# A change to a kernel

A Trainium2 kernel in Tile for eight cores. Each change is traced through the code before it is run; then its result is given, and at the end why.

## The inputs

From the reference program:

~~~python
D_MODEL = 1024
BATCH = 1
SEQ = 256
DEPTH = 2
HEAD_DIM = 64
N_MIXERS = 2
MOBA_HEADS = 16
MOBA_BLOCK = 256
MOBA_TOPK = 3
MOBA_Q_CHUNK = 32
DIL_GROUPS = ((128, 1), (512, 4), (2048, 16))
DIL_HEADS_PER_GROUP = 4
DIL_HEADS = DIL_HEADS_PER_GROUP * len(DIL_GROUPS)
DIL_BLOCK = 128
D_FF = 4 * D_MODEL
ROPE_THETA = 10000.0
LN_EPS = 1e-5
DEEPNORM_ALPHA = (2.0 * DEPTH) ** 0.25
DEEPNORM_BETA = (8.0 * DEPTH) ** -0.25
N_LAYERS_A = (DEPTH + N_MIXERS - 1) // N_MIXERS
N_LAYERS_B = DEPTH // N_MIXERS
kernel_name = "hybrid_moba_dilated_sqrelu_deepnorm"
_drawn_inputs = setup_float32
def setup_float32(seed: int = 0) -> dict:
    key = jax.random.key(0)
    ks = jax.random.split(key, 12)
    f32 = jnp.float32
    moba_w = MOBA_HEADS * HEAD_DIM
    dil_w = DIL_HEADS * HEAD_DIM
    x = jax.random.normal(ks[0], (BATCH, SEQ, D_MODEL), f32)
    moba_w_qkv = jax.random.normal(ks[1], (N_LAYERS_A, D_MODEL, 3 * moba_w), f32) * D_MODEL ** -0.5
    moba_w_o = jax.random.normal(ks[2], (N_LAYERS_A, moba_w, D_MODEL), f32) * (moba_w ** -0.5 * DEEPNORM_BETA)
    dil_w_qkv = jax.random.normal(ks[3], (N_LAYERS_B, D_MODEL, 3 * dil_w), f32) * D_MODEL ** -0.5
    dil_w_o = jax.random.normal(ks[4], (N_LAYERS_B, dil_w, D_MODEL), f32) * (dil_w ** -0.5 * DEEPNORM_BETA)
    mlp_w_in = jax.random.normal(ks[5], (DEPTH, D_MODEL, D_FF), f32) * D_MODEL ** -0.5
    mlp_w_out = jax.random.normal(ks[6], (DEPTH, D_FF, D_MODEL), f32) * (D_FF ** -0.5 * DEEPNORM_BETA)
    ln_mix_g = 1.0 + 0.02 * jax.random.normal(ks[7], (DEPTH, D_MODEL), f32)
    ln_mix_b = 0.02 * jax.random.normal(ks[8], (DEPTH, D_MODEL), f32)
    ln_mlp_g = 1.0 + 0.02 * jax.random.normal(ks[9], (DEPTH, D_MODEL), f32)
    ln_mlp_b = 0.02 * jax.random.normal(ks[10], (DEPTH, D_MODEL), f32)
    return {"x": x, "moba_w_qkv": moba_w_qkv, "moba_w_o": moba_w_o,
            "dil_w_qkv": dil_w_qkv, "dil_w_o": dil_w_o,
            "mlp_w_in": mlp_w_in, "mlp_w_out": mlp_w_out,
            "ln_mix_g": ln_mix_g, "ln_mix_b": ln_mix_b,
            "ln_mlp_g": ln_mlp_g, "ln_mlp_b": ln_mlp_b}
def setup_float32(seed=0):
    import zlib
    import numpy as np
    out = dict(_drawn_inputs(seed))
    spreads = {}
    factors = {}
    for name, (base, spread) in spreads.items():
        noise = np.random.default_rng([zlib.crc32(name.encode()), seed]).standard_normal(out[name].shape)
        drawn = base * np.exp(spread * noise) if base else spread * noise
        out[name] = __import__('jax').numpy.asarray(drawn.astype(out[name].dtype))
    for name, factor in factors.items():
        out[name] = (out[name] * factor).astype(out[name].dtype)
    return out
def setup_inputs():
    return {k: jnp.asarray(v).astype(jnp.bfloat16) for k, v in setup_float32(0).items()}
~~~

## The kernel

This version passes the check below.

~~~python
import numpy as np
import ml_dtypes
import concourse.bass as bass
from concourse import mybir
BF = mybir.dt.bfloat16
F32 = mybir.dt.float32
ACT = mybir.ActivationFunctionType
ALU = mybir.AluOpType
AX = mybir.AxisListType
ALPHA = float((2.0 * 2) ** 0.25)
EPS = 1e-5
NEG = -1.0e30
D = 1024
def input_shard_spec():
    m = ("core_a", "core_b", "hbm")
    return {
        "mlp_w_in": (None, None, m),
        "mlp_w_out": (None, m, None),
    }
def _tables():
    inv = 1.0 / (10000.0 ** (np.arange(0, 64, 2, dtype=np.float32) / 64))
    ang = np.arange(256, dtype=np.float32)[:, None] * inv[None, :]
    cos, sin = np.cos(ang).T, np.sin(ang).T
    c128 = np.tile(cos, (4, 1))
    s128 = np.concatenate([-sin, sin, -sin, sin], 0)
    ident = np.eye(128)
    perm = np.zeros((128, 128))
    for m in range(128):
        perm[m ^ 32, m] = 1.0
    qi, ki = np.arange(128)[:, None], np.arange(128)[None, :]
    tri = np.where(ki <= qi, 0.0, NEG)
    tabs = np.concatenate([ident, perm, tri, c128, s128], 1).astype(ml_dtypes.bfloat16)
    mb = np.zeros((2, 128, 3, 256), np.float32)
    for half in range(2):
        qa = 128 * half + np.arange(128).reshape(16, 8).T.reshape(128, 1)
        ka = np.arange(256).reshape(2, 16, 8).transpose(2, 0, 1).reshape(1, 256)
        d = qa - ka
        mb[half, :, 0] = np.where((d >= 0) & (d <= 128), 0, NEG)
        mb[half, :, 1] = np.where((d >= 0) & (d % 4 == 0), 0, NEG)
        mb[half, :, 2] = np.where((d >= 0) & (d % 16 == 0), 0, NEG)
    mb = mb[:, :, [0, 2, 1], :].astype(ml_dtypes.bfloat16)
    p = np.arange(128)
    blk = np.where(p[:, None] % 32 == p[None, :] % 32, 1.0 / D, 0.0).astype(np.float32)
    sel = np.where(np.arange(4)[:, None] == p[None, :] // 32, 1.0, 0.0).astype(ml_dtypes.bfloat16)
    return tabs, mb, blk, sel
def kernel(tc, ins, outs):
    nc = tc.nc
    out = outs[0]
    x = ins["x"]
    PE, DV, SC, SP = nc.tensor, nc.vector, nc.scalar, nc.sync
    tabs_np, mb_np, blk_np, sel_np = _tables()
    tabs_d = nc.inline_tensor(tabs_np, name="tabs")
    mb_d = nc.inline_tensor(mb_np, name="maskb")
    blk_d = nc.inline_tensor(blk_np, name="blk")
    sel_d = nc.inline_tensor(sel_np, name="sel")
    ET = mybir.EngineType
    with (
        tc.sbuf_pool(name="sb", bufs=1) as sb,
        tc.psum_pool(name="ps", bufs=1) as pp,
        tc.manual_schedule(engines={ET.PE, ET.DVE, ET.Activation, ET.SP}),
    ):
        uid = [0]
        def T(shape, dt=BF, name=None):
            uid[0] += 1
            return sb.tile(shape, dt, name=f"{name or 't'}{uid[0]}")
        def PS(bank, shape, dt=F32, name="p"):
            uid[0] += 1
            return pp.tile(shape, dt, name=f"{name}{uid[0]}", offset=2048 * bank)
        def gate(later, earlier):
            tc.add_manual_dep(
                later.ins, earlier.ins.name,
                mybir.DependencyInfo(mybir.DependencyClass.Sync, mybir.DependencyReason.DATA),
                reason="pace the load behind an exchange",
            )
        zero = T([128, 512], BF, "zero")
        DV.memset(zero[:], 0.0)
        scratch = PS(7, [128, 512])
        def warm(n, cols=512):
            for _ in range(n):
                PE.matmul(scratch[:, 0:cols], lhsT=zero[:, 0:128], rhs=zero[:, 0:cols], start=True, stop=True)
        tabs = T([128, 896], BF, "tabs")
        xs = T([128, 2, D], BF, "x")
        SP.dma_start(out=xs[:, 0, :], in_=x[0, 0:128, :])
        SC.dma_start(out=tabs[:, 0:128], in_=tabs_d[:, 0:128])
        SC.dma_start(out=xs[:, 1, :], in_=x[0, 128:256, :])
        pid = SP.partition_id()
        SC.preload_act_table_set("natural_log_exp_and_others")
        ident, tri = tabs[:, 0:128], tabs[:, 256:384]
        perm_t = T([128, 128], BF, "perm")
        perm = perm_t[:]
        cosT, sinT = tabs[:, 384:640], tabs[:, 640:896]
        wqkv = ins["moba_w_qkv"][0].rearrange("(k p) f -> p k f", p=128)
        wA = []
        for t in (1, 0, 2):
            w = T([128, 8, 128], BF, "wA")
            for ks in ([slice(0, 4), slice(4, 8)] if t == 0 else [slice(0, 8)]):
                SP.dma_start(out=w[:, ks, :], in_=wqkv[:, ks, bass.ds(pid * 128 + 1024 * t, 128)])
            if t == 0:
                SP.dma_start(out=tabs[:, 256:896], in_=tabs_d[:, 256:896])
            wA.append(w)
        wk, wq, wv = wA
        hx = T([128, 256], BF, "hx")
        SP.dma_start(
            out=hx[:],
            in_=x[0].rearrange("(t s) (c j) -> s c t j", s=8, c=4)[bass.ds(pid, 1)].rearrange("s c t j -> (s c) t j"),
        )
        sel = T([128, 128], BF, "sel")
        pc = T([128, 4, 2, 256], BF, "pc")
        nc.gpsimd.memset(sel[:], 0.0)
        nc.gpsimd.memset(pc[:], 0.0)
        nc.gpsimd.dma_start(out=sel[0:4, :], in_=sel_d[:, :])
        for i, nm in enumerate(("ln_mix_g", "ln_mix_b", "ln_mlp_g", "ln_mlp_b")):
            nc.gpsimd.dma_start(out=pc[0:4, i, :, :], in_=ins[nm].rearrange("l (c j) -> c l j", c=4))
        blk = T([128, 128], F32, "blk")
        woA = T([128, 8, D], BF, "woA")
        wo_v = ins["moba_w_o"][0].rearrange("(k p) f -> p k f", p=128)
        for i in range(4):
            SP.dma_start(out=woA[:, 2 * i:2 * i + 2, :], in_=wo_v[:, 2 * i:2 * i + 2, :])
        win = [T([128, 8, 512], BF, "win") for _ in range(2)]
        wout = [T([128, 4, D], BF, "wout") for _ in range(2)]
        def load_win(l, after, fs=(0, 1)):
            v = ins["mlp_w_in"][l].rearrange("(k p) f -> p k f", p=128)
            for f in fs:
                for i in range(2):
                    sl = slice(f + 4 * i, f + 4 * i + 3, 2)
                    d = SP.dma_start(out=win[l][:, sl, :], in_=v[:, sl, :])
                    gate(d, after)
        def load_wout(l, after, lo=0, hi=4):
            v = ins["mlp_w_out"][l].rearrange("(k p) f -> p k f", p=128)
            for i in range(lo, hi):
                d = SP.dma_start(out=wout[l][:, i, :], in_=v[:, i, :])
                gate(d, after)
        hi64 = (pid // 2) * 64
        half = pid % 2
        dqkv = ins["dil_w_qkv"][0].rearrange("(k p) f -> p k f", p=128)
        wB = T([128, 8, 9, 64], BF, "wB")
        WORD = [(1, 0), (1, 1), (0, 0), (0, 1), (1, 2), (0, 2), (2, 0), (2, 1), (2, 2)]
        def load_wB(lo, hi, after):
            for pos in range(lo, hi):
                t, g = WORD[pos]
                d = SP.dma_start(out=wB[:, :, pos, :], in_=dqkv[:, :, bass.ds(hi64 + 768 * t + 256 * g, 64)])
                gate(d, after)
        mb = T([128, 768], BF, "mb")
        woB1 = T([128, 4, D], BF, "woB1")
        woB2 = T([64, 4, D], BF, "woB2")
        dwo = ins["dil_w_o"][0].rearrange("(g h d) f -> g d h f", g=3, h=4)
        def load_B(after):
            SP.dma_start(
                out=mb[:],
                in_=mb_d[:, :, :, :].rearrange("h q g k -> h q (g k)")[bass.ds(half, 1)].rearrange("h q k -> (h q) k"),
            )
            SP.dma_start(out=woB1[0:64, :, :], in_=dwo[0])
            SP.dma_start(out=woB1[64:128, :, :], in_=dwo[1])
            SP.dma_start(out=woB2[:], in_=dwo[2])
        oA_s, oA_r = T([128, 8, 32], BF, "oAs"), T([128, 8, 32], BF, "oAr")
        oB_s, oB_r = T([128, 8, 2, 16], BF, "oBs"), T([128, 2, 8, 16], BF, "oBr")
        hT_s = [[T([128, 4, 32], BF, "hTs") for _ in range(2)] for _ in range(3)]
        hT_r = [[T([128, 2, 8, 32], BF, "hTr") for _ in range(4)] for _ in range(3)]
        pt_s = [[T([128, 8, 64], BF, "pts") for _ in range(4)] for _ in range(2)]
        pt_r = [[T([128, 8, 64], BF, "ptr") for _ in range(4)] for _ in range(2)]
        y_s, y_r = T([128, 256], BF, "ys"), T([128, 8, 256], BF, "yr")
        rT_s = [T([128, 32], BF, "rTs") for _ in range(3)]
        rT_r = [T([128, 8, 32], BF, "rTr") for _ in range(3)]
        shared = [oA_r, oB_r, y_r] + sum(hT_r, []) + sum(pt_r, []) + rT_r
        NS = 26
        G = [list(range(8))]
        with tc.collective(replica_groups=G, shared_outs=[t[:] for t in shared], sems=NS) as cc:
            sem_i = [0]
            def xch(dst, src, pat):
                dst, src = (t[:] if not isinstance(t, bass.AP) else t for t in (dst, src))
                s = cc.sems[sem_i[0]]
                sem_i[0] += 1
                kw = dict(rearrange=pat) if pat.split("->")[0].count("S") else dict(repeat=pat)
                inc = cc.remote_dma_broadcast_einops(dst, src, remote_sem=s, **kw)
                cc.wait_inc(s, inc, acquire=[dst])
            warm(5)
            gbc = T([128, 3, 8, 32], BF, "gbc")
            DV.memset(gbc[:], 0.0)
            kqs = T([128, 1], F32, "kqs")
            DV.memset(kqs[0:64, :], 1.0)
            DV.memset(kqs[64:128, :], 0.125)
            sTx = [T([128, 4, 32], BF, "sTx") for _ in range(3)]
            for n in range(3):
                DV.memset(sTx[n][:], 0.0)
            epst = T([128, 1], F32, "eps")
            DV.memset(epst[:], EPS)
            ones = T([128, 128], BF, "ones")
            DV.memset(ones[:], 1.0)
            xT = T([128, 8, 256], BF, "xT")
            for t in range(2):
                for i, cp in enumerate((SC.copy, DV.tensor_copy)):
                    p = PS(2 * t + i, [128, 4, 128], BF)
                    for k in range(4):
                        PE.transpose(p[:, k, :], xs[:, t, 512 * i + 128 * k:512 * i + 128 * k + 128], ident)
                    cp(xT[:, 4 * i:4 * i + 4, 128 * t:128 * t + 128], p[:])
            warm(1)
            pv_ = lambda ap: ap.rearrange("p (a b f) -> p a b f", b=2, f=32)
            for b_ in range(2):
                DV.tensor_copy(pv_(perm)[:, :, b_, :], pv_(ident)[:, :, 1 - b_, :])
            def proj(p, w):
                for k in range(8):
                    PE.matmul(p[:], lhsT=w[:, k, :], rhs=xT[:, k, :], start=(k == 0), stop=(k == 7))
            pK, pQ = PS(4, [128, 256]), PS(5, [128, 256])
            pKp, pQp = PS(6, [128, 256]), PS(0, [128, 256])
            rawk, rawq = T([128, 256], BF, "rawk"), T([128, 256], BF, "rawq")
            qr = T([128, 256], BF, "qr")
            proj(pK, wk)
            SC.copy(rawk[:], pK[:])
            warm(1)
            proj(pQ, wq)
            SC.activation(rawq[:], pQ[:], ACT.Copy, scale=0.125)
            PE.matmul(pKp[:], lhsT=perm, rhs=rawk[:], start=True, stop=True)
            tri3 = T([128, 384], BF, "tri3")
            DV.memset(tri3[:, 128:256], 0.0)
            DV.tensor_copy(tri3[:, 0:128], tri)
            DV.tensor_copy(tri3[:, 256:384], tri)
            SA = [[PS(2 + 2 * t + h, [128, 128 + 128 * t]) for h in range(2)] for t in range(2)]
            PE.matmul(pQp[:], lhsT=perm, rhs=rawq[:], start=True, stop=True)
            for t in range(2):
                for h in range(2):
                    PE.matmul(SA[t][h][:], lhsT=ident, rhs=tri3[:, 128 * t:128 + 256 * t], start=True, stop=False)
            def rot(dst, raw, pp_, cos, sin, t=None):
                rows, n = raw.shape[0], raw.shape[1]
                t1, t2 = T([rows, n], BF, "t1"), T([rows, n], BF, "t2")
                DV.tensor_mul(t1[:], raw, cos)
                DV.tensor_mul(t2[:], pp_, sin)
                if dst is not None:
                    DV.tensor_add(dst, t1[:], t2[:])
                return t1, t2
            kparts = rot(None, rawk[:], pKp[:], cosT, sinT)
            rot(qr[:], rawq[:], pQp[:], cosT, sinT)
            warm(2)
            for t in range(2):
                for h in range(2):
                    r0 = 64 * h
                    for i, kp in enumerate(kparts):
                        PE.matmul(SA[t][h][:], lhsT=qr[r0:r0 + 64, 128 * t:128 * t + 128], rhs=kp[r0:r0 + 64, 0:128 + 128 * t], start=False, stop=(i == 1), tile_position=(r0, 0))
            vA = T([128, 2, 128], BF, "vA")
            pV = PS(1, [128, 2, 128])
            for t in range(2):
                for k in range(8):
                    PE.matmul(pV[:, t, :], lhsT=xT[:, k, 128 * t:128 * t + 128], rhs=wv[:, k, :], start=(k == 0), stop=(k == 7))
            nm = T([128, 2, 2], F32, "nm")
            P_ = T([128, 2, 384], BF, "P")
            for t, (a, b) in enumerate(((0, 128), (128, 384))):
                for h in range(2):
                    DV.tensor_reduce(nm[:, h, t:t + 1], SA[t][h][:], axis=AX.X, op=ALU.max, negate=True)
                    SC.activation(P_[:, h, a:b], SA[t][h][:], ACT.Exp, bias=nm[:, h, t:t + 1])
            SC.copy(vA[:], pV[:])
            PTp = [PS(6, [128, 2, 128], BF), PS(0, [128, 2, 128], BF), PS(1, [128, 2, 128], BF)]
            PT = T([128, 6, 128], BF, "PT")
            Zp, Op = [PS(2, [128, 128]), PS(4, [128, 128])], [PS(3, [128, 128]), PS(5, [128, 128])]
            for h in range(2):
                PE.transpose(PTp[0][:, h, :], P_[:, h, 0:128], ident)
            DV.tensor_copy(PT[:, 0:2, :], PTp[0][:])
            warm(1)
            for h in range(2):
                for j in range(2):
                    PE.transpose(PTp[1 + h][:, j, :], P_[:, h, 128 + 128 * j:256 + 128 * j], ident)
                DV.tensor_copy(PT[:, 2 + 2 * h:4 + 2 * h, :], PTp[1 + h][:])
            par = T([128, 4, 2, 256], BF, "par")
            rZ = T([128, 256], F32, "rZ")
            oA_v = oA_s[:].rearrange("p s (h i) -> p h i s", h=2)
            for t in range(2):
                for dst, is_z in ((Zp[t], True), (Op[t], False)):
                    for h in range(2):
                        r0 = 64 * h
                        for j in range(t + 1):
                            blk_i = h if t == 0 else 2 + 2 * h + j
                            lt = ones[:, 0:64] if is_z else vA[:, j, r0:r0 + 64]
                            PE.matmul(dst[r0:r0 + 64, :], lhsT=lt, rhs=PT[:, blk_i, :], start=(j == 0), stop=(j == t), tile_position=(0, r0))
                cs = slice(128 * t, 128 * t + 128)
                SC.activation(rZ[:, cs], Zp[t][:], ACT.Ln)
                SC.activation(rZ[:, cs], rZ[:, cs], ACT.Exp, scale=-1.0)
                lastA = DV.tensor_mul(
                    oA_v[:, t], Op[t][:].rearrange("p (i s) -> p i s", s=8), rZ[:, cs].rearrange("p (i s) -> p i s", s=8)
                )
            xch(oA_r, oA_s, "R p S f -> S p R f")
            for i in range(4):
                p = PS((6, 0, 1, 2)[i], [128, 512])
                PE.matmul(p[:], lhsT=sel[:], rhs=pc[:, i, :, :].rearrange("c l j -> c (l j)"), start=True, stop=True)
                SC.copy(par[:, i, :, :].rearrange("p l j -> p (l j)"), p[:])
            LN_ID = ((0, 0), (1, 0), (0, 1))
            gp = PS(4, [128, 3, 2, 2, 4])
            for n, (kind, li) in enumerate(LN_ID):
                for q in range(2):
                    for f in range(2):
                        PE.matmul(gp[:, n, q, f, :], lhsT=pc[:, 2 * kind + q, li, 128 * f:128 * f + 128], rhs=ident[:, 0:4], start=True, stop=True)
            warm(3)
            load_win(0, lastA)
            aI = T([128, 2, 128], BF, "aI")
            a_hi = float(np.float32(ALPHA).astype(ml_dtypes.bfloat16))
            DV.tensor_scalar_mul(aI[:, 0, :], ident, a_hi)
            DV.tensor_scalar_mul(aI[:, 1, :], ident, ALPHA - a_hi)
            col = T([128, 32], F32, "col")
            DV.tensor_reduce(col[:], ident.rearrange("p (c t) -> p t c", c=4), axis=AX.X, op=ALU.add)
            for c in range(4):
                DV.tensor_scalar_mul(blk[:, 32 * c:32 * c + 32], col[:], 1.0 / D)
            half_v = DV.partition_id() % 2
            half_s = SC.partition_id() % 2
            cosB, sinB = T([128, 256], BF, "cB"), T([128, 256], BF, "sB")
            cosq, sinq = T([128, 128], BF, "cq"), T([128, 128], BF, "sq")
            for d, s_ in ((cosB, cosT), (sinB, sinT)):
                DV.tensor_copy(d[:].rearrange("p (r t) -> p r t", r=8), s_.rearrange("p (t r) -> p r t", r=8))
            for d, s_ in ((cosq, cosT), (sinq, sinT)):
                DV.tensor_copy(d[:].rearrange("p (r i) -> p r i", r=8), s_[:, bass.ds(half_v * 128, 128)].rearrange("p (i r) -> p r i", r=8))
            for n in range(3):
                DV.tensor_copy(gbc[:, n, :, 0:2].rearrange("p (c f) q -> p c f q", f=2), gp[:, n].rearrange("p q f c -> p c f q"))
            ecol, emat = T([128, 1], BF, "ecol"), T([128, 128], BF, "emat")
            DV.tensor_add(ecol[:], ident[:, 2:3], ident[:, 3:4])
            DV.tensor_copy(emat[:], ecol[:].to_broadcast([128, 128]))
            def residual(zs, hprev):
                for f in range(2):
                    for i in range(2):
                        PE.matmul(zs[f][:], lhsT=aI[:, i, :], rhs=hprev[:, 128 * f:128 * f + 128], start=(i == 0), stop=False)
            def stats_mm(p, st):
                for f in range(2):
                    PE.matmul(p[:], lhsT=blk[:], rhs=st[:, f, :], start=(f == 0), stop=(f == 1))
            def ln_out(zs, st_bank, li, kind, eps_ap, dst):
                st = T([128, 2, 2], F32, "st")
                junk = T([128, 2, 128], BF, "junk")
                p = PS(st_bank, [128, 2])
                for f in range(2):
                    DV.tensor_reduce(st[:, f, 0:1], zs[f][:], axis=AX.X, op=ALU.add)
                    SC.activation(junk[:, f, :], zs[f][:], ACT.Square, accum_out=st[:, f, 1:2])
                stats_mm(p, st)
                nv, lnv, rs = T([128, 1], F32, "nv"), T([128, 1], F32, "lnv"), T([128, 1], F32, "rs")
                DV.tensor_scalar(nv[:], p[:, 0:1], p[:, 0:1], p[:, 1:2], ALU.mult, ALU.subtract)
                SC.activation(lnv[:], nv[:], ACT.Ln, bias=eps_ap, scale=-1.0)
                SC.activation(rs[:], lnv[:], ACT.Exp, scale=-0.5)
                t1 = T([128, 2, 128], F32, "lt1")
                g, b = par[:, 2 * kind, li, :], par[:, 2 * kind + 1, li, :]
                for f in range(2):
                    DV.scalar_tensor_tensor(t1[:, f, :], zs[f][:], p[:, 0:1], g[:, 128 * f:128 * f + 128], ALU.subtract, ALU.mult)
                for f in range(2):
                    fs = slice(128 * f, 128 * f + 128)
                    DV.scalar_tensor_tensor(dst[:, fs], t1[:, f, :], rs[:], b[:, fs], ALU.mult, ALU.add)
            class Fold:
                def __init__(self, n, zs, st_bank, t_banks, eps_ap):
                    self.n, self.zs, self.st_bank = n, zs, st_bank
                    kind, li = LN_ID[n]
                    self.g, self.b = par[:, 2 * kind, li, :], par[:, 2 * kind + 1, li, :]
                    st = T([128, 2, 2], F32, "st")
                    junk = T([128, 2, 128], BF, "junk")
                    zg = T([128, 256], BF, "zg")
                    tp = [PS(b_, [128, 128], BF) for b_ in t_banks]
                    def S(f):
                        DV.tensor_reduce(st[:, f, 0:1], zs[f][:], axis=AX.X, op=ALU.add)
                    def Q(f):
                        SC.activation(junk[:, f, :], zs[f][:], ACT.Square, accum_out=st[:, f, 1:2])
                    def Z(f):
                        fs = slice(128 * f, 128 * f + 128)
                        DV.tensor_mul(zg[:, fs], zs[f][:], self.g[:, fs])
                        PE.transpose(tp[f][:], zg[:, fs], ident)
                    def send(f):
                        e = (SC.copy if f == 0 else DV.tensor_copy)(hT_s[n][f][:].rearrange("p c t -> p (c t)"), tp[f][:])
                        for cp in range(2):
                            xch(hT_r[n][2 * f + cp], hT_s[n][f][:, 2 * cp:2 * cp + 2, :], "R p c t -> S p c R t")
                        return e
                    self.st, self.eps_ap = st, eps_ap
                    def first():
                        Z(0)
                        S(0)
                        Q(0)
                        send(0)
                    def second():
                        Z(1)
                        S(1)
                        Q(1)
                        self.sent = send(1)
                    def both():
                        Z(0)
                        Q(0)
                        Z(1)
                        send(0)
                        S(1)
                        S(0)
                        Q(1)
                        self.sent = send(1)
                    self.first, self.second, self.both = first, second, both
                def scalars(self, want_rs):
                    n = self.n
                    p = PS(self.st_bank, [128, 2])
                    stats_mm(p, self.st)
                    nv, lnv, nm_, rs = (T([128, 1], F32, "lnsc") for _ in range(4))
                    DV.tensor_scalar(nv[:], p[:, 0:1], p[:, 0:1], p[:, 1:2], ALU.mult, ALU.subtract)
                    DV.tensor_scalar_mul(nm_[:], p[:, 0:1], -1.0)
                    DV.tensor_copy(sTx[n][:, :, 0], nm_[:].to_broadcast([128, 4]))
                    SC.activation(lnv[:], nv[:], ACT.Ln, bias=self.eps_ap, scale=-1.0)
                    SC.activation(sTx[n][:, :, 1], lnv[:].to_broadcast([128, 4]), ACT.Exp, scale=0.5)
                    SC.activation(rs[:], lnv[:], ACT.Exp, scale=-0.5)
                    if want_rs:
                        SC.activation(sTx[n][:, :, 2], lnv[:].to_broadcast([128, 4]), ACT.Exp, scale=-0.5)
                        DV.tensor_sub(sTx[n][:, :, 3], rs[:].to_broadcast([128, 4]), sTx[n][:, :, 2])
                    self.nv, self.nm, self.rs = nv, nm_, rs
                def rows(self, bank):
                    n = self.n
                    p = PS(bank, [128, 32])
                    PE.matmul(p[:], lhsT=sTx[n][0:32].rearrange("t c q -> t (c q)"), rhs=ident[0:32, 0:32], start=True, stop=True)
                    e = DV.tensor_copy(rT_s[n][:], p[:])
                    xch(rT_r[n], rT_s[n], "R p t -> S p R t")
                    return e
                def centred(self):
                    self.t1 = T([128, 256], F32, "ct")
                    for f in range(2):
                        fs = slice(128 * f, 128 * f + 128)
                        DV.scalar_tensor_tensor(self.t1[:, fs], self.zs[f][:], self.nm[:], self.g[:, fs], ALU.add, ALU.mult)
                def h(self, dt):
                    h = T([128, 256], dt, "h")
                    DV.scalar_tensor_tensor(h[:], self.t1[:], self.rs[:], self.b, ALU.mult, ALU.add)
                    return h
            def uv_mm(n, p, w, ks, r):
                for i, k in enumerate(ks):
                    PE.matmul(p[32 * i:32 * i + 32, :], lhsT=gbc[:, n, k, :], rhs=w[:, k, :], start=(r == 0), stop=(r == 1), tile_position=(0, 32 * i))
            def hT_chunk(n, k):
                c, f = k // 2, k % 2
                return hT_r[n][2 * f + c // 2][:, c % 2, :, :].rearrange("p r t -> p (r t)")
            KF = [[0, 2, 4, 6], [1, 3, 5, 7]]
            zA = [PS(3, [128, 128]), PS(5, [128, 128])]
            residual(zA, hx[:])
            for R in range(8):
                for f in range(2):
                    for c in range(4):
                        PE.matmul(zA[f][32 * c:32 * c + 32, :], lhsT=oA_r[:, R, :], rhs=woA[:, R, 256 * c + 128 * f:256 * c + 128 * f + 128], start=False, stop=(R == 7), tile_position=(0, 32 * c))
            def mlp_fold(l, F, rows_bank, uv_bank, after_rows=None, after_p=None, nxt=None):
                n = F.n
                uvp = PS(uv_bank, [128, 512])
                uvs = T([128, 512], BF, "uvs")
                warm(1)
                uv_mm(n, uvp, win[l], KF[0], 0)
                F.scalars(False)
                uv_mm(n, uvp, win[l], KF[1], 1)
                SC.copy(uvs[:], uvp[:])
                warm(1)
                a = T([128, 4, 256], BF, "a")
                up = [PS(b_, [128, 256]) for b_ in (0, 1, 2, 6)]
                def up_mm(j, k):
                    PE.matmul(up[j][:], lhsT=win[l][:, k, 128 * j:128 * j + 128], rhs=hT_chunk(n, k), start=(k == 0), stop=False)
                for j in range(4):
                    up_mm(j, 0)
                for j in range(4):
                    up_mm(j, 2)
                F.centred()
                ge = F.rows(rows_bank)
                if after_rows:
                    after_rows(ge)
                ve, va, epn = (T([128, 1], F32, "ve") for _ in range(3))
                DV.tensor_scalar(ve[:], F.nv[:], -1.0, F.eps_ap, ALU.mult, ALU.add)
                DV.tensor_scalar_mul(va[:], ve[:], ALPHA)
                DV.tensor_scalar(epn[:], ve[:], ve[:], EPS, ALU.mult, ALU.mult)
                h32 = F.h(F32)
                hs = T([128, 2, 256], BF, "hs")
                DV.tensor_scalar_mul(hs[:, 0, :], h32[:], va[:])
                DV.scalar_tensor_tensor(hs[:, 1, :], h32[:], va[:], hs[:, 0, :], ALU.mult, ALU.subtract)
                for k in (4, 6):
                    for j in range(4):
                        up_mm(j, k)
                rows = rT_r[n][:].rearrange("p r t -> p (r t)")
                for j in range(4):
                    for k in KF[1]:
                        up_mm(j, k)
                    PE.matmul(up[j][:], lhsT=uvs[:, 128 * j:128 * j + 128], rhs=rows, start=False, stop=True)
                    r = T([128, 256], F32, "r")
                    SC.activation(r[:], up[j][:], ACT.Relu)
                    DV.tensor_mul(a[:, j, :], r[:], r[:])
                po = [[PS(b_, [128, 256]) for b_ in bb] for bb in ((4, 5), (3, 0), (6, 4), (5, 3))]
                def mm_out(qs, js):
                    for j in js:
                        for q in qs:
                            f, cp = q // 2, q % 2
                            for ci in range(2):
                                m = 2 * (2 * cp + ci) + f
                                PE.matmul(po[q][ci][:], lhsT=wout[l][:, j, 128 * m:128 * m + 128], rhs=a[:, j, :], start=(j == 0), stop=(j == 3))
                def piece(q):
                    dv = pt_s[l][q][:].rearrange("p s (c t) -> p c s t", c=2)
                    s8_ = lambda ap: ap.rearrange("p (s t) -> p s t", s=8)
                    SC.copy(dv[:, 0], s8_(po[q][0][:]))
                    r = DV.tensor_copy(dv[:, 1], s8_(po[q][1][:]))
                    xch(pt_r[l][q], pt_s[l][q], "R p S f -> S p R f")
                    if after_p:
                        after_p(q, r)
                mm_out([0, 1], range(3))
                for q in range(2):
                    mm_out([q], [3])
                    piece(q)
                zs = [PS(1, [128, 128]), PS(2, [128, 128])]
                for q in range(2, 4):
                    mm_out([q], range(4))
                    piece(q)
                for f in range(2):
                    for i in range(2):
                        PE.matmul(zs[f][:], lhsT=ident, rhs=hs[:, i, 128 * f:128 * f + 128], start=(i == 0), stop=False)
                G_ = Fold(nxt, zs, 0, (6, 4), epn[:]) if nxt else None
                for f in range(2):
                    for cp in range(2):
                        if f == 1 and cp == 0:
                            warm(2)
                        if f == 1 and cp == 1 and G_:
                            G_.first()
                        for R in range(8):
                            PE.matmul(zs[f][64 * cp:64 * cp + 64, :], lhsT=pt_r[l][2 * f + cp][:, R, :], rhs=ident, start=False, stop=(R == 7), tile_position=(0, 64 * cp))
                if G_:
                    G_.second()
                    return G_
                return zs, epn
            F0 = Fold(0, zA, 4, (6, 1), epst[:])
            F0.both()
            load_wout(0, F0.sent, 0, 1)
            def rows0(ge):
                load_wout(0, ge, 1, 4)
                load_wB(0, 3, ge)
            F1 = mlp_fold(0, F0, 4, 2, rows0, lambda q, i: load_wB(*((3, 4), (4, 5), (5, 5), (5, 7))[q], i), nxt=1)
            load_wB(7, 8, F1.sent)
            wBf = wB[:].rearrange("p k b f -> p k (b f)")
            pk = [PS(b_, [128, 256]) for b_ in (6, 4, 5)]
            pv = [PS(1 + t, [128, 192]) for t in range(2)]
            uvp1, uvp2 = PS(5, [128, 384]), PS(2, [128, 192])
            uvk, uvv = T([128, 384], BF, "uvk"), T([128, 192], BF, "uvv")
            def kqproj(i, ks):
                for k in ks:
                    PE.matmul(pk[i][:], lhsT=wBf[:, k, 128 * i:128 * i + 128], rhs=hT_chunk(1, k), start=(k == 0), stop=False)
            rows1 = rT_r[1][:].rearrange("p r t -> p (r t)")
            def kqfin(i):
                PE.matmul(pk[i][:], lhsT=uvk[:, 128 * i:128 * i + 128], rhs=rows1, start=False, stop=True)
            def vmm(t):
                for ki, k in enumerate(KF[0] + KF[1]):
                    PE.matmul(pv[t][:], lhsT=hT_chunk(1, k)[:, 128 * t:128 * t + 128], rhs=wBf[:, k, 384:576], start=(ki == 0), stop=False)
            warm(1)
            uv_mm(1, uvp1, wBf[:, :, 0:384], KF[0], 0)
            F1.scalars(True)
            uv_mm(1, uvp1, wBf[:, :, 0:384], KF[1], 1)
            SC.copy(uvk[:], uvp1[:])
            F1.centred()
            for ks in ((0, 2), (4, 6)):
                for i in range(2):
                    kqproj(i, ks)
            kqproj(0, KF[1])
            ge = F1.rows(0)
            h1 = F1.h(BF)
            load_wB(8, 9, ge)
            load_B(ge)
            load_win(1, ge, (0,))
            kqproj(1, KF[1])
            kqproj(2, KF[0] + KF[1])
            rsb = PS(3, [128, 256])
            rcp = PS(0, [128, 2])
            kqfin(0)
            PE.matmul(rsb[:], lhsT=emat[:], rhs=rows1, start=True, stop=True)
            kqfin(1)
            kqfin(2)
            for t in range(2):
                PE.matmul(rcp[:, t:t + 1], lhsT=rows1[:, 128 * t:128 * t + 128], rhs=ecol[:], start=True, stop=True)
            own = lambda ap, hv: ap.rearrange("p (r h i) -> p r h i", h=2, r=8)[:, :, bass.ds(hv, 1), :].rearrange("p r h i -> p r (h i)")
            o8 = lambda ap: ap.rearrange("p (r i) -> p r i", r=8)
            rsc = T([128, 2], F32, "rsc")
            cosR, sinR = T([128, 256], BF, "cosR"), T([128, 256], BF, "sinR")
            cosqR, sinqR = T([128, 128], BF, "cosqR"), T([128, 128], BF, "sinqR")
            DV.tensor_mul(cosR[:], cosB[:], rsb[:])
            DV.tensor_mul(sinR[:], sinB[:], rsb[:])
            for d, s_ in ((cosqR, cosq), (sinqR, sinq)):
                DV.tensor_mul(o8(d[:]), o8(s_[:]), own(rsb[:], half_v))
            DV.tensor_copy(rsc[:], rcp[:])
            raw01, rawq1, rawkq = T([128, 256], BF, "raw01"), T([128, 128], BF, "rawq1"), T([128, 256], BF, "rawkq")
            SC.copy(raw01[:], pk[0][:])
            SC.activation(o8(rawq1[:]), own(pk[1][:], half_s), ACT.Copy, scale=0.125)
            pp1, pp2, pp3 = PS(0, [128, 256]), PS(6, [128, 128]), PS(3, [128, 256])
            SB01, SB2 = PS(4, [128, 1024]), PS(6, [128, 256])
            SG = [SB01[:, 0:256], SB01[:, 512:768], SB2[:]]
            vb = T([128, 2, 192], BF, "vB")
            def vfin(t):
                PE.matmul(pv[t][:], lhsT=rows1[:, 128 * t:128 * t + 128], rhs=uvv[:], start=False, stop=True)
                SC.activation(vb[:, t, :], pv[t][:], ACT.Copy, scale=rsc[:, t:t + 1])
            for r in range(2):
                uv_mm(1, uvp2, wBf[:, :, 384:576], KF[r], r)
            PE.matmul(pp1[:], lhsT=perm, rhs=raw01[:], start=True, stop=True)
            SC.activation(rawkq[:], pk[2][:], ACT.Copy, scale=kqs[:])
            PE.matmul(pp2[:], lhsT=perm, rhs=rawq1[:], start=True, stop=True)
            SC.copy(uvv[:], uvp2[:])
            vmm(0)
            PE.matmul(pp3[:], lhsT=perm, rhs=rawkq[:], start=True, stop=True)
            for g, lo in ((0, 0), (1, 512)):
                PE.matmul(SG[g], lhsT=ident, rhs=mb[:, lo:lo + 256], start=True, stop=False)
            vfin(0)
            q01, q2 = T([128, 128], BF, "q01"), T([64, 128], BF, "q2")
            ta = [T([128, 256], BF, "ta"), T([128, 128], BF, "ta"), T([128, 256], BF, "ta")]
            tb = [T([128, 256], BF, "tb"), T([128, 128], BF, "tb"), T([128, 256], BF, "tb")]
            nc.gpsimd.tensor_mul(ta[0][:], raw01[:], cosR[:])
            nc.gpsimd.tensor_mul(ta[2][:], rawkq[:], cosR[:])
            DV.tensor_mul(ta[1][:], rawq1[:], cosqR[:])
            DV.tensor_mul(tb[1][:], pp2[:], sinqR[:])
            DV.tensor_mul(tb[0][:], pp1[:], sinR[:])
            DV.tensor_add(q01[:], ta[1][:], tb[1][:])
            DV.tensor_mul(tb[2][:], pp3[:], sinR[:])
            DV.tensor_add(o8(q2[:]), own(ta[2][64:128, :], half_v), own(tb[2][64:128, :], half_v))
            for g in range(2):
                r0 = 64 * g
                for i, kp in enumerate((ta[0], tb[0])):
                    PE.matmul(SG[g], lhsT=q01[r0:r0 + 64, :], rhs=kp[r0:r0 + 64, :], start=False, stop=(i == 1), tile_position=(r0, 0))
            PE.matmul(SG[2], lhsT=ident, rhs=mb[:, 256:512], start=True, stop=False)
            vmm(1)
            vfin(1)
            for i, kp in enumerate((ta[2], tb[2])):
                PE.matmul(SG[2], lhsT=q2[:], rhs=kp[0:64, :], start=False, stop=(i == 1), tile_position=(0, 0))
            m2, nmB = T([128, 2], F32, "m2"), T([128, 1], F32, "nmB")
            DV.tensor_reduce(m2[:, 0:1], SB01[:].rearrange("p (b k) -> p b k", b=2)[:, :, 0:256], axis=AX.XY, op=ALU.max)
            DV.tensor_reduce(m2[:, 1:2], SB2[:], axis=AX.X, op=ALU.max)
            DV.tensor_reduce(nmB[:], m2[:], axis=AX.X, op=ALU.max, negate=True)
            PB = T([128, 3, 256], BF, "PB")
            PTB = T([128, 3, 2, 128], BF, "PTB")
            for g in range(3):
                SC.activation(PB[:, g, :], SG[g], ACT.Exp, bias=nmB[:])
            warm(6)
            pts = [PS(b_, [128, 2, 128], BF) for b_ in (1, 2, 0)]
            OB, ZB = PS(3, [128, 2, 128]), PS(4, [128, 128])
            for g in range(3):
                for t in range(2):
                    PE.transpose(pts[g][:, t, :], PB[:, g, 128 * t:128 * t + 128], ident)
                DV.tensor_copy(PTB[:, g], pts[g][:])
            for g in range(3):
                for t in range(2):
                    PE.matmul(ZB[:], lhsT=ones[:], rhs=PTB[:, g, t, :], start=(g == 0 and t == 0), stop=(g == 2 and t == 1))
            for g in range(3):
                o, tp = ((OB[0:64, 0, :], 0), (OB[64:128, 0, :], 64), (OB[0:64, 1, :], 0))[g]
                for t in range(2):
                    PE.matmul(o, lhsT=vb[:, t, 64 * g:64 * g + 64], rhs=PTB[:, g, t, :], start=(t == 0), stop=(t == 1), tile_position=(0, tp))
            DV.memset(oB_s[64:128, :, 1, :], 0.0)
            rZB = T([128, 128], F32, "rZB")
            SC.activation(rZB[:], ZB[:], ACT.Ln)
            SC.activation(rZB[:], rZB[:], ACT.Exp, scale=-1.0)
            s8 = lambda ap: ap.rearrange("p (s i) -> p s i", s=8)
            DV.tensor_mul(oB_s[:, :, 0, :], s8(OB[:, 0, :]), s8(rZB[:]))
            lastB = DV.tensor_mul(oB_s[0:64, :, 1, :], s8(OB[0:64, 1, :]), s8(rZB[0:64, :]))
            xch(oB_r, oB_s, "R p S q i -> S p q R i")
            load_win(1, lastB, (1,))
            zB = [PS(3, [128, 128]), PS(5, [128, 128])]
            F2 = Fold(2, zB, 4, (6, 1), epst[:])
            residual(zB, h1[:])
            warm(4)
            for f in range(2):
                for hi in range(4):
                    if f == 1 and hi == 3:
                        F2.first()
                    for w, lo, rows in ((woB1, 0, 128), (woB2, 1, 64)):
                        for c in range(4):
                            PE.matmul(zB[f][32 * c:32 * c + 32, :], lhsT=oB_r[0:rows, lo, 2 * hi:2 * hi + 2, :].rearrange("p r i -> p (r i)"), rhs=w[:, hi, 256 * c + 128 * f:256 * c + 128 * f + 128], start=False, stop=(hi == 3 and lo == 1), tile_position=(0, 32 * c))
            F2.second()
            load_wout(1, F2.sent, 0, 1)
            zs, epn = mlp_fold(1, F2, 4, 2, lambda ge: load_wout(1, ge, 1, 4))
            ln_out(zs, 0, 1, 1, epn[:], y_s[:])
            xch(y_r, y_s, "R p f -> S p R f")
        ov = out[0].rearrange("(t r) (c f) -> c t r f", r=8, c=4)
        for c in range(4):
            (SC if c == 2 else SP).dma_start(out=ov[c], in_=y_r[32 * c:32 * c + 32, :, :])
~~~

## The check

Each version is built for the chip and then run in the instruction-level simulator with its race detector on. The run must end, and the outputs must be finite and agree with the reference within bounds. A version can fail by a data race, a semaphore race, a deadlock, NaN or inf, wrong values, a read of memory that it has not written, or a refusal by the build. The simulator fills memory that was never written with NaN and refuses most reads of bytes that still belong to an earlier tile. Tile gives a tile its slot at its first write; tiles of one tag take their slots in the order in which the code first writes them, while other ready work may be reordered; a deadlock over slots is found when the kernel is built. The race detector takes semaphore waits and drains, with what follows from them, as order. Queue order serves between TensorE's matmuls and transposes, except in the row-tile case below; on another engine it does not order a compute instruction's write after an earlier compute instruction's read, whatever the distance. It also counts as data races, when nothing orders them, two engines on one PSUM bank and 32-partition quadrant, reads included; two matmuls from different row tiles of one tiling mode into one bank and quadrant; and two Pool instructions in which different Q7 cores both read or both write the same 16 partitions, the cores being counted from each operand's start partition. A wait on an engine's compute instruction covers its earlier compute instructions. Most reads of SBUF or PSUM bytes last written under another tensor's name are refused, padding included.

## Change 1, to the kernel above

~~~diff
--- before.py
+++ after.py
@@ -142,7 +142,7 @@
                 gate(d, after)
         mb = T([128, 768], BF, "mb")
         woB1 = T([128, 4, D], BF, "woB1")
-        woB2 = T([64, 4, D], BF, "woB2")
+        woB2 = T([128, 2, D], BF, "woB2")
         dwo = ins["dil_w_o"][0].rearrange("(g h d) f -> g d h f", g=3, h=4)
         def load_B(after):
             SP.dma_start(
@@ -151,7 +151,8 @@
             )
             SP.dma_start(out=woB1[0:64, :, :], in_=dwo[0])
             SP.dma_start(out=woB1[64:128, :, :], in_=dwo[1])
-            SP.dma_start(out=woB2[:], in_=dwo[2])
+            for b_ in range(2):
+                SP.dma_start(out=woB2[64 * b_:64 * b_ + 64, :, :], in_=dwo[2][:, b_::2, :])
         oA_s, oA_r = T([128, 8, 32], BF, "oAs"), T([128, 8, 32], BF, "oAr")
         oB_s, oB_r = T([128, 8, 2, 16], BF, "oBs"), T([128, 2, 8, 16], BF, "oBr")
         hT_s = [[T([128, 4, 32], BF, "hTs") for _ in range(2)] for _ in range(3)]
@@ -162,7 +163,7 @@
         rT_s = [T([128, 32], BF, "rTs") for _ in range(3)]
         rT_r = [T([128, 8, 32], BF, "rTr") for _ in range(3)]
         shared = [oA_r, oB_r, y_r] + sum(hT_r, []) + sum(pt_r, []) + rT_r
-        NS = 26
+        NS = 27
         G = [list(range(8))]
         with tc.collective(replica_groups=G, shared_outs=[t[:] for t in shared], sems=NS) as cc:
             sem_i = [0]
@@ -315,11 +316,11 @@
                         PE.matmul(zs[f][:], lhsT=aI[:, i, :], rhs=hprev[:, 128 * f:128 * f + 128], start=(i == 0), stop=False)
             def stats_mm(p, st):
                 for f in range(2):
-                    PE.matmul(p[:], lhsT=blk[:], rhs=st[:, f, :], start=(f == 0), stop=(f == 1))
+                    PE.matmul(p, lhsT=blk[:], rhs=st[:, f, :], start=(f == 0), stop=(f == 1))
             def ln_out(zs, st_bank, li, kind, eps_ap, dst):
                 st = T([128, 2, 2], F32, "st")
                 junk = T([128, 2, 128], BF, "junk")
-                p = PS(st_bank, [128, 2])
+                p = PS(st_bank, [128, 2])[:]
                 for f in range(2):
                     DV.tensor_reduce(st[:, f, 0:1], zs[f][:], axis=AX.X, op=ALU.add)
                     SC.activation(junk[:, f, :], zs[f][:], ACT.Square, accum_out=st[:, f, 1:2])
@@ -380,7 +381,7 @@
                     self.first, self.second, self.both = first, second, both
                 def scalars(self, want_rs):
                     n = self.n
-                    p = PS(self.st_bank, [128, 2])
+                    p = scratch[:, 0:2] if self.st_bank is None else PS(self.st_bank, [128, 2])[:]
                     stats_mm(p, self.st)
                     nv, lnv, nm_, rs = (T([128, 1], F32, "lnsc") for _ in range(4))
                     DV.tensor_scalar(nv[:], p[:, 0:1], p[:, 0:1], p[:, 1:2], ALU.mult, ALU.subtract)
@@ -395,9 +396,9 @@
                     self.nv, self.nm, self.rs = nv, nm_, rs
                 def rows(self, bank):
                     n = self.n
-                    p = PS(bank, [128, 32])
-                    PE.matmul(p[:], lhsT=sTx[n][0:32].rearrange("t c q -> t (c q)"), rhs=ident[0:32, 0:32], start=True, stop=True)
-                    e = DV.tensor_copy(rT_s[n][:], p[:])
+                    p = scratch[:, 0:32] if bank is None else PS(bank, [128, 32])[:]
+                    PE.matmul(p, lhsT=sTx[n][0:32].rearrange("t c q -> t (c q)"), rhs=ident[0:32, 0:32], start=True, stop=True)
+                    e = DV.tensor_copy(rT_s[n][:], p)
                     xch(rT_r[n], rT_s[n], "R p t -> S p R t")
                     return e
                 def centred(self):
@@ -422,26 +423,29 @@
                 for f in range(2):
                     for c in range(4):
                         PE.matmul(zA[f][32 * c:32 * c + 32, :], lhsT=oA_r[:, R, :], rhs=woA[:, R, 256 * c + 128 * f:256 * c + 128 * f + 128], start=False, stop=(R == 7), tile_position=(0, 32 * c))
-            def mlp_fold(l, F, rows_bank, uv_bank, after_rows=None, after_p=None, nxt=None):
+            def mlp_uv(l, n, bank):
+                uvp = PS(bank, [128, 512])
+                uv_mm(n, uvp, win[l], KF[0], 0)
+                return uvp
+            def mlp_fold(l, F, rows_bank, uvp, after_rows=None, after_p=None, nxt=None):
                 n = F.n
-                uvp = PS(uv_bank, [128, 512])
                 uvs = T([128, 512], BF, "uvs")
-                warm(1)
-                uv_mm(n, uvp, win[l], KF[0], 0)
                 F.scalars(False)
-                uv_mm(n, uvp, win[l], KF[1], 1)
-                SC.copy(uvs[:], uvp[:])
-                warm(1)
                 a = T([128, 4, 256], BF, "a")
                 up = [PS(b_, [128, 256]) for b_ in (0, 1, 2, 6)]
                 def up_mm(j, k):
                     PE.matmul(up[j][:], lhsT=win[l][:, k, 128 * j:128 * j + 128], rhs=hT_chunk(n, k), start=(k == 0), stop=False)
+                for k in (0, 2):
+                    for j in range(4):
+                        up_mm(j, k)
+                ge = F.rows(rows_bank)
+                F.centred()
                 for j in range(4):
-                    up_mm(j, 0)
+                    up_mm(j, 4)
+                uv_mm(n, uvp, win[l], KF[1], 1)
+                SC.copy(uvs[:], uvp[:])
                 for j in range(4):
-                    up_mm(j, 2)
-                F.centred()
-                ge = F.rows(rows_bank)
+                    up_mm(j, 6)
                 if after_rows:
                     after_rows(ge)
                 ve, va, epn = (T([128, 1], F32, "ve") for _ in range(3))
@@ -452,9 +456,6 @@
                 hs = T([128, 2, 256], BF, "hs")
                 DV.tensor_scalar_mul(hs[:, 0, :], h32[:], va[:])
                 DV.scalar_tensor_tensor(hs[:, 1, :], h32[:], va[:], hs[:, 0, :], ALU.mult, ALU.subtract)
-                for k in (4, 6):
-                    for j in range(4):
-                        up_mm(j, k)
                 rows = rT_r[n][:].rearrange("p r t -> p (r t)")
                 for j in range(4):
                     for k in KF[1]:
@@ -503,13 +504,14 @@
                     G_.second()
                     return G_
                 return zs, epn
-            F0 = Fold(0, zA, 4, (6, 1), epst[:])
+            F0 = Fold(0, zA, None, (6, 1), epst[:])
             F0.both()
             load_wout(0, F0.sent, 0, 1)
+            pre = mlp_uv(0, 0, 4)
             def rows0(ge):
                 load_wout(0, ge, 1, 4)
                 load_wB(0, 3, ge)
-            F1 = mlp_fold(0, F0, 4, 2, rows0, lambda q, i: load_wB(*((3, 4), (4, 5), (5, 5), (5, 7))[q], i), nxt=1)
+            F1 = mlp_fold(0, F0, None, pre, rows0, lambda q, i: load_wB(*((3, 4), (4, 5), (5, 5), (5, 7))[q], i), nxt=1)
             load_wB(7, 8, F1.sent)
             wBf = wB[:].rearrange("p k b f -> p k (b f)")
             pk = [PS(b_, [128, 256]) for b_ in (6, 4, 5)]
@@ -525,22 +527,20 @@
             def vmm(t):
                 for ki, k in enumerate(KF[0] + KF[1]):
                     PE.matmul(pv[t][:], lhsT=hT_chunk(1, k)[:, 128 * t:128 * t + 128], rhs=wBf[:, k, 384:576], start=(ki == 0), stop=False)
-            warm(1)
             uv_mm(1, uvp1, wBf[:, :, 0:384], KF[0], 0)
             F1.scalars(True)
             uv_mm(1, uvp1, wBf[:, :, 0:384], KF[1], 1)
             SC.copy(uvk[:], uvp1[:])
+            for i in range(2):
+                kqproj(i, KF[0])
+            ge = F1.rows(0)
             F1.centred()
-            for ks in ((0, 2), (4, 6)):
-                for i in range(2):
-                    kqproj(i, ks)
-            kqproj(0, KF[1])
-            ge = F1.rows(0)
             h1 = F1.h(BF)
             load_wB(8, 9, ge)
             load_B(ge)
-            load_win(1, ge, (0,))
-            kqproj(1, KF[1])
+            load_win(1, ge)
+            for i in range(2):
+                kqproj(i, KF[1])
             kqproj(2, KF[0] + KF[1])
             rsb = PS(3, [128, 256])
             rcp = PS(0, [128, 2])
@@ -597,10 +597,10 @@
                 for i, kp in enumerate((ta[0], tb[0])):
                     PE.matmul(SG[g], lhsT=q01[r0:r0 + 64, :], rhs=kp[r0:r0 + 64, :], start=False, stop=(i == 1), tile_position=(r0, 0))
             PE.matmul(SG[2], lhsT=ident, rhs=mb[:, 256:512], start=True, stop=False)
+            for i, kp in enumerate((ta[2], tb[2])):
+                PE.matmul(SG[2], lhsT=q2[:], rhs=kp[0:64, :], start=False, stop=(i == 1), tile_position=(0, 0))
             vmm(1)
             vfin(1)
-            for i, kp in enumerate((ta[2], tb[2])):
-                PE.matmul(SG[2], lhsT=q2[:], rhs=kp[0:64, :], start=False, stop=(i == 1), tile_position=(0, 0))
             m2, nmB = T([128, 2], F32, "m2"), T([128, 1], F32, "nmB")
             DV.tensor_reduce(m2[:, 0:1], SB01[:].rearrange("p (b k) -> p b k", b=2)[:, :, 0:256], axis=AX.XY, op=ALU.max)
             DV.tensor_reduce(m2[:, 1:2], SB2[:], axis=AX.X, op=ALU.max)
@@ -609,7 +609,7 @@
             PTB = T([128, 3, 2, 128], BF, "PTB")
             for g in range(3):
                 SC.activation(PB[:, g, :], SG[g], ACT.Exp, bias=nmB[:])
-            warm(6)
+            warm(2)
             pts = [PS(b_, [128, 2, 128], BF) for b_ in (1, 2, 0)]
             OB, ZB = PS(3, [128, 2, 128]), PS(4, [128, 128])
             for g in range(3):
@@ -619,35 +619,45 @@
             for g in range(3):
                 for t in range(2):
                     PE.matmul(ZB[:], lhsT=ones[:], rhs=PTB[:, g, t, :], start=(g == 0 and t == 0), stop=(g == 2 and t == 1))
-            for g in range(3):
-                o, tp = ((OB[0:64, 0, :], 0), (OB[64:128, 0, :], 64), (OB[0:64, 1, :], 0))[g]
+            for g, o, tp in ((0, OB[0:64, 0, :], 0), (1, OB[64:128, 0, :], 64), (2, OB[0:64, 1, :], 0), (2, OB[64:128, 1, :], 64)):
                 for t in range(2):
                     PE.matmul(o, lhsT=vb[:, t, 64 * g:64 * g + 64], rhs=PTB[:, g, t, :], start=(t == 0), stop=(t == 1), tile_position=(0, tp))
-            DV.memset(oB_s[64:128, :, 1, :], 0.0)
             rZB = T([128, 128], F32, "rZB")
             SC.activation(rZB[:], ZB[:], ACT.Ln)
             SC.activation(rZB[:], rZB[:], ACT.Exp, scale=-1.0)
-            s8 = lambda ap: ap.rearrange("p (s i) -> p s i", s=8)
-            DV.tensor_mul(oB_s[:, :, 0, :], s8(OB[:, 0, :]), s8(rZB[:]))
-            lastB = DV.tensor_mul(oB_s[0:64, :, 1, :], s8(OB[0:64, 1, :]), s8(rZB[0:64, :]))
+            lastB = DV.tensor_mul(
+                oB_s[:].rearrange("p s q i -> p q s i"),
+                OB[:].rearrange("p q (s i) -> p q s i", s=8),
+                rZB[:].rearrange("p (o s i) -> p o s i", o=1, s=8).to_broadcast([128, 2, 8, 16]),
+            )
             xch(oB_r, oB_s, "R p S q i -> S p q R i")
-            load_win(1, lastB, (1,))
+            pre = mlp_uv(1, 2, 4)
             zB = [PS(3, [128, 128]), PS(5, [128, 128])]
-            F2 = Fold(2, zB, 4, (6, 1), epst[:])
+            F2 = Fold(2, zB, None, (6, 1), epst[:])
             residual(zB, h1[:])
-            warm(4)
+            warm(2)
+            oB2 = T([128, 2, 32], BF, "oB2")
+            for b_ in range(2):
+                hs_ = slice(64 * b_, 64 * b_ + 64)
+                DV.tensor_copy(
+                    oB2[hs_].rearrange("p a (r i) -> p a r i", r=2),
+                    oB_r[hs_, 1].rearrange("p (a b r) i -> p a b r i", b=2, r=2)[:, :, b_],
+                )
             for f in range(2):
-                for hi in range(4):
-                    if f == 1 and hi == 3:
+                wo_in = [(oB_r[:, 0, 2 * hi:2 * hi + 2, :].rearrange("p r i -> p (r i)"), woB1[:, hi, :]) for hi in range(4)]
+                wo_in += [(oB2[:, hp, :], woB2[:, hp, :]) for hp in range(2)]
+                for n_, (lt, w) in enumerate(wo_in):
+                    if f == 1 and n_ == 4:
                         F2.first()
-                    for w, lo, rows in ((woB1, 0, 128), (woB2, 1, 64)):
-                        for c in range(4):
-                            PE.matmul(zB[f][32 * c:32 * c + 32, :], lhsT=oB_r[0:rows, lo, 2 * hi:2 * hi + 2, :].rearrange("p r i -> p (r i)"), rhs=w[:, hi, 256 * c + 128 * f:256 * c + 128 * f + 128], start=False, stop=(hi == 3 and lo == 1), tile_position=(0, 32 * c))
+                    for c in range(4):
+                        PE.matmul(zB[f][32 * c:32 * c + 32, :], lhsT=lt, rhs=w[:, 256 * c + 128 * f:256 * c + 128 * f + 128], start=False, stop=(n_ == 5), tile_position=(0, 32 * c))
             F2.second()
             load_wout(1, F2.sent, 0, 1)
-            zs, epn = mlp_fold(1, F2, 4, 2, lambda ge: load_wout(1, ge, 1, 4))
+            zs, epn = mlp_fold(1, F2, None, pre, lambda ge: load_wout(1, ge, 1, 4))
             ln_out(zs, 0, 1, 1, epn[:], y_s[:])
-            xch(y_r, y_s, "R p f -> S p R f")
+            for i in range(2):
+                ps_ = slice(64 * i, 64 * i + 64)
+                xch(y_r[ps_], y_s[ps_], "R p f -> S p R f")
         ov = out[0].rearrange("(t r) (c f) -> c t r f", r=8, c=4)
         for c in range(4):
-            (SC if c == 2 else SP).dma_start(out=ov[c], in_=y_r[32 * c:32 * c + 32, :, :])
+            (SC if c % 2 else SP).dma_start(out=ov[c], in_=y_r[32 * c:32 * c + 32, :, :])
~~~

### Trace

1. The hunks, in order.
   - `woB2` changes from `[64, 4, D]` to `[128, 2, D]`, with two loads from `dwo[2][:, b_::2, :]`.
   - `NS` goes from 26 to 27.
   - `stats_mm`, `ln_out`, `scalars` and `rows` pass APs. A `None` bank selects `scratch` (bank 7).
   - `mlp_uv` is split out with its tile in bank 4, and `mlp_fold` is reordered.
   - `F0` and `F2` use `None`. Stage B reorders `rows`, `centred` and `kqproj`, and `load_win(1, ge)` loads both halves.
   - The `SG[2]` score matmuls move before `vmm(1)`. Warm counts shrink.
   - `OB[64:128, 1, :]` gets a matmul, the memset of `oB_s` goes, and one `tensor_mul` writes `oB_s`.
   - `oB2` is new, and the output projection runs six full-height steps.
   - `y` is exchanged in two partition halves. Output DMAs alternate queues.

2. Does 27 match the exchanges? oA is 1. Each of three Folds sends f = 0, 1 times cp = 0, 1, so 12. `rows` runs three times, 3. `piece` runs four times for two layers, 8. oB is 1 and y is now 2. The sum is 27, with indices 0 to 26 each used once, so no semaphore is shared.

3. `woB2` layout. For b_ = 0 the slice `0::2` picks heads 0, 2. For b_ = 1, `1::2` picks heads 1, 3. Each source is [64, 2, 1024], equal to `woB2[64 * b_:64 * b_ + 64, :, :]`. Thus row 64b+d at hp holds head 2hp+b. Per-partition size falls from 8 KiB to 4 KiB, and `oB2` adds 128 bytes, so space shrinks.

4. `oB2` layout. The copy reads `oB_r[hs_, 1]`, [64, 8, 16], as `p (a b r) i` at b = b_, so rank R = 4a+2b+r. Ranks 2hi and 2hi+1 hold head hi because `hi64 = (pid // 2) * 64`; therefore hi = 2a+b. With `lhsT=oB2[:, hp, :]` and `woB2[:, hp, :]`, a = hp, and the heads agree on both partition halves. Column order r*16+i is the earlier one. hp = 0 sums heads 0 and 1, and hp = 1 sums heads 2 and 3. Each is counted once.

5. Who writes `oB_r[64:128, 1]` meaningfully? The former memset zeroed those rows of `oB_s`. Now `(2, OB[64:128, 1, :], 64)` produces group 2 there, and the wide `tensor_mul` writes every row and both q. The receiver gets real group 2 values in the upper half, which step 4 needs. No byte of `oB_s` is left unwritten.

6. Does the fourth OB group clear a live sum? Its start clears bits of bank 3 in quadrants 2 and 3. Group 1 in those quadrants has already run t = 0, 1 and stopped. The Trainium skill's PSUM page says `first_mm` clears bits, not data, so its columns 0 to 127 survive. All four groups have K = 128, so no row tiles differ.

7. Is the wide multiply legal? The output is `p q s i`, sizes 128, 2, 8, 16. OB has the same shape by splitting its 128 columns. `rZB` gives o = 1, s = 8, i = 16, broadcast to 2 on o. That is three free dims per operand, which the three-dimensional tensor_tensor layout takes. Only OB is in PSUM, and all start at partition 0. Each q reads the same 1/Z, as the two removed multiplies did.

8. `scratch` as a statistics bank. `stats_mm` writes columns 0:2; `nv` and `nm_` read them on VectorE; then `rows` writes columns 0:32 and VectorE copies them out. Can a `warm` fall between and destroy the values? In `mlp_fold` the leading two `warm(1)` are removed, and the next is `warm(2)` inside the return loop, after `rows`. The PE write after the VectorE read is on the same tile, so Tile orders it by its same-bank tracking. Bank 7 belongs to no other tile, so no name changes.

9. Bank 4 for `uvp`, layer 0. Earlier owner `gp` is read by the `gbc` copies before `pre`. From `pre` to `SC.copy(uvs[:], uvp[:])` the other writes go to bank 7 and to `up` banks 0, 1, 2, 6. The next owner, `po[0][0]`, comes after that copy. The open group keeps its bits.

10. Bank 4, layer 1. Earlier owner `ZB` is read by the `Ln` activation before `pre`. Until `mlp_fold`, `zB` uses 3 and 5, and `F2` transposes into 6 and 1. `F2.st_bank` is now `None`, so the former claim on 4 is gone.

11. Is `win[1]` there for `mlp_uv(1, 2, 4)`? `load_win(1, ge)` runs f = 0 and f = 1, filling k = 0, 2, 4, 6 and 1, 3, 5, 7. It is issued in the code before `pre`. Its gate is the `F1.rows` copy, which depends on nothing in stage B attention. No cycle forms.

12. `mlp_fold` order. Each `up[j]` gets k = 0 (start), 2, 4, 6, then 1, 3, 5, 7, then the `uvs` product: all eight once. `tp` in banks 6 and 1 was copied out by `send`. `F.rows` before `F.centred` needs `sTx`, set by `scalars`; `centred` reads `nm` and `zs`, whose banks 3 and 5 (zA, zB) are reused only by `po` later. `h32` still follows `centred`.

13. Stage B order. `kqproj` for i = 0, 1 takes KF[0] then KF[1], with start only at k = 0; i = 2 takes all eight. `pk[2]` shares bank 5 with `uvp1`, copied to `uvk` first. `rows(0)` shares bank 0 with the statistics, read by then. `F1.centred` reads `zs` in banks 1 and 2 before `uvp2` and `pv` write them.

14. `SG[2]` moved ahead of `vmm(1)`. `q2`, `ta[2]` and `tb[2]` are written before it in the code. `pp2` in bank 6 was read by `tb[1]` before the mask matmul. `pv[1]` uses bank 2, after `uvp2` was copied. `vb[:, 1]` is still written before the OB matmuls.

15. Projection loop. `F2.first()` at f = 1, n_ = 4 reads only `zB[0]`, which stopped at f = 0, n_ = 5; `zB[1]` is read after the loop by `second`. At f = 0, n_ = 0 to 3 use `woB1[:, hi, :]`; n_ = 4, 5 use `oB2`. The four column tiles share one row tile.

16. The y halves. `xch` accepts `y_r[ps_]` since a slice is an AP. Destination [64, 8, 256] and source [64, 256] fit `R p f -> S p R f`, and each half has its own semaphore and acquire range. Output c = 0, 1 reads rows 0 to 63 and c = 2, 3 rows 64 to 127, each within one half. The body of `remote_dma_broadcast_einops`, which `xch` calls, is not shown, so its treatment of a start at partition 64 is not visible.

17. Removed names: `s8` had uses only in the removed multiplies; `piece` has its own `s8_`. Nothing dangling remains.

18. Weighing: no step reached a fault. The riskiest new access is the upper half of `oB2` and `oB_r`, closed by the matmul `(2, OB[64:128, 1, :], 64)` and the full-height `lastB`. What remains is builder acceptance of the partition-sliced exchange and the middle-dimension broadcast. The forecast is a pass.

Verdict before the run: it passes the check (chance of passing: 84 in 100).

### Result

The version passed the check.

## Why change 1 passed

A near version deadlocked:

~~~text
concourse.bass_interp.DeadlockException: Deadlock detected!
Tile p140_548 (needed by I-552, InstMatmult from kernel.py::437) is waiting for a slot of tag 'offset=4096 bytes=2048 bufs=1 align_bytes=32' of pool 'ps' (bufs=1); all of that tag's slots are held by p130_526.
If the tiles on a line above must be live at the same time, raise bufs= for their tag or give some of them another tag.
If tiles on the same bytes must be live at the same time, give one of them other bytes, for example with offset= or a larger ring window.
Core 0, ins I-553, InstMatmult from kernel.py::437 deadlocked waiting for instruction I-552, InstMatmult from kernel.py::437 to start in instruction I-553
[cut]
~~~

From that version to this one (the hunks that bear on the fault; 2 others are left out):

~~~diff
--- before.py
+++ after.py
@@ -397,7 +397,7 @@
                 def rows(self, bank):
                     n = self.n
-                    p = PS(bank, [128, 32])
-                    PE.matmul(p[:], lhsT=sTx[n][0:32].rearrange("t c q -> t (c q)"), rhs=ident[0:32, 0:32], start=True, stop=True)
-                    e = DV.tensor_copy(rT_s[n][:], p[:])
+                    p = scratch[:, 0:32] if bank is None else PS(bank, [128, 32])[:]
+                    PE.matmul(p, lhsT=sTx[n][0:32].rearrange("t c q -> t (c q)"), rhs=ident[0:32, 0:32], start=True, stop=True)
+                    e = DV.tensor_copy(rT_s[n][:], p)
                     xch(rT_r[n], rT_s[n], "R p t -> S p R t")
                     return e
@@ -505,12 +505,12 @@
                     return G_
                 return zs, epn
-            F0 = Fold(0, zA, 4, (6, 1), epst[:])
+            F0 = Fold(0, zA, None, (6, 1), epst[:])
             F0.both()
             load_wout(0, F0.sent, 0, 1)
-            pre = mlp_uv(0, 0, 2)
+            pre = mlp_uv(0, 0, 4)
             def rows0(ge):
                 load_wout(0, ge, 1, 4)
                 load_wB(0, 3, ge)
-            F1 = mlp_fold(0, F0, 4, pre, rows0, lambda q, i: load_wB(*((3, 4), (4, 5), (5, 5), (5, 7))[q], i), nxt=1)
+            F1 = mlp_fold(0, F0, None, pre, rows0, lambda q, i: load_wB(*((3, 4), (4, 5), (5, 5), (5, 7))[q], i), nxt=1)
             load_wB(7, 8, F1.sent)
             wBf = wB[:].rearrange("p k b f -> p k (b f)")
@@ -632,7 +632,7 @@
             )
             xch(oB_r, oB_s, "R p S q i -> S p q R i")
-            pre = mlp_uv(1, 2, 2)
+            pre = mlp_uv(1, 2, 4)
             zB = [PS(3, [128, 128]), PS(5, [128, 128])]
-            F2 = Fold(2, zB, 4, (6, 1), epst[:])
+            F2 = Fold(2, zB, None, (6, 1), epst[:])
             residual(zB, h1[:])
             warm(2)
@@ -654,5 +654,5 @@
             F2.second()
             load_wout(1, F2.sent, 0, 1)
-            zs, epn = mlp_fold(1, F2, 4, pre, lambda ge: load_wout(1, ge, 1, 4))
+            zs, epn = mlp_fold(1, F2, None, pre, lambda ge: load_wout(1, ge, 1, 4))
             ln_out(zs, 0, 1, 1, epn[:], y_s[:])
             for i in range(2):
~~~

The version could most easily have broken over the bank of the early `uvp` tile. `mlp_uv` now writes `uvp` with the KF[0] products, before `mlp_fold` runs its first `up_mm` calls, while KF[1] and `SC.copy(uvs[:], uvp[:])` come after `up_mm` for k = 0, 2 and 4. `uvp` is therefore live while `up` holds banks 0, 1, 2 and 6.

The near version called `mlp_uv(0, 0, 2)`. Its message says a tile of tag `offset=4096` (bank 2, since 2048 * 2 = 4096) waits for a slot held by p130_526. The names carry the count in `uid`: counted through the code, the tile of `mlp_uv` for layer 0 is number 130, then come `uvs` 131, the statistics tile 132, the four of `scalars` 133 to 136, `a` 137 and `up` 138 to 141. The holder is therefore `uvp` and the waiter `up[2]`: `up[2]` is needed first on TensorE, and the matmuls that let `uvp` go stand behind it in the same queue. The rule, from the message, is that tiles live together on the same bytes need other bytes.

`mlp_uv(0, 0, 4)` and `mlp_uv(1, 2, 4)` move `uvp` to bank 4, which `up` never uses. Its next tile is `po[0][0]`, after the copy. Bank 4 was also the bank for statistics and rows, which run inside `uvp`'s life, so `None` sends those to `scratch` in bank 7, an existing tile that needs no new slot.

On a chip. No chip run of this version is shown, and a pass in the simulator leaves that open.

The trace in hindsight. The forecast was right. Steps 8 to 10 decided it: bank 4 for `uvp`, `scratch` for statistics and rows.

Step 8 holds: inside `mlp_fold` the next `warm` after the statistics is the `warm(2)` of the return loop. The `warm(2)` that follows `residual(zB, h1[:])` stands outside `mlp_fold` and before `F2.scalars`, so it cannot destroy the statistics either.

Step 16's "`xch` accepts `y_r[ps_]` since a slice is an AP" left open `remote_dma_broadcast_einops`, which is not shown, as it said; the pass settles acceptance for the build and the simulator only. The broadcast doubt in step 18 is settled likewise. The recount of 27 exchanges (1 + 12 + 3 + 8 + 1 + 2) holds.

To carry over. When a matmul group is started earlier in a kernel with fixed PSUM offsets, list every tile first written between its first write and its last read, and check that none on the same bytes must be written before that last read can run, since its first write waits for it.
